# A change to a kernel

A Trainium2 kernel in raw Bass. Each change is traced through the code before it is run; then its result is given, and at the end why.

## The inputs

From the reference program:

~~~python
D_MODEL = 1024
BATCH = 1
SEQ = 256
DEPTH = 2
HEAD_DIM = 64
ROPE_THETA = 500000.0
ROPE_DIM = HEAD_DIM // 4
Q_BLOCK = 128
NORM_EPS = 1e-5
D_FF = -(-8 * D_MODEL // (3 * 256)) * 256
MOBA_HEADS = 8
MOBA_BLOCK = 256
MOBA_TOPK = 3
MOBA_Q = 64
DIFF_HEADS = 4
DIFF_V = 2 * HEAD_DIM
NSA_HEADS = 8
NSA_GROUPS = 2
NSA_CMP_LEN = 32
NSA_CMP_STRIDE = 16
NSA_CMP_HIDDEN = 256
NSA_SEL_BLOCK = 64
NSA_SEL_TOPK = 16
NSA_WINDOW = 512
NSA_FORCE_BONUS = 1e3
MLA_HEADS = 8
MLA_Q_RANK = 256
MLA_KV_RANK = 128
MLA_NOPE = 64
MLA_ROPE = 32
MLA_V = 64
EV_SIZES = [MOBA_HEADS * HEAD_DIM] * 3 + [DIFF_HEADS * 2 * HEAD_DIM] * 2 + [DIFF_HEADS * DIFF_V]
EV_IN = sum(EV_SIZES)
EV_OUT = MOBA_HEADS * HEAD_DIM + DIFF_HEADS * DIFF_V
OD_SIZES = ([NSA_HEADS * HEAD_DIM] + [NSA_GROUPS * HEAD_DIM] * 6 + [NSA_HEADS * 3]
            + [MLA_Q_RANK, MLA_KV_RANK, MLA_ROPE])
OD_IN = sum(OD_SIZES)
OD_OUT = NSA_HEADS * HEAD_DIM + MLA_HEADS * MLA_V
~~~

The reference program's inputs, by name, type and shape:

~~~text
x: float32 [1, 256, 1024]
positions: int32 [1, 256]
attn_norm: float32 [2, 1024]
ffn_norm: float32 [2, 1024]
final_norm: float32 [1024]
ffn_w_gate: float32 [2, 1024, 2816]
ffn_w_up: float32 [2, 1024, 2816]
ffn_w_down: float32 [2, 2816, 1024]
ev_w_in: float32 [1, 1024, 3072]
ev_w_out: float32 [1, 1024, 1024]
diff_lambda_q1: float32 [1, 64]
diff_lambda_k1: float32 [1, 64]
diff_lambda_q2: float32 [1, 64]
diff_lambda_k2: float32 [1, 64]
diff_subln: float32 [1, 128]
od_w_in: float32 [1, 1024, 1720]
od_w_out: float32 [1, 1024, 1024]
nsa_gate_b: float32 [1, 24]
nsa_pe_k: float32 [1, 32, 64]
nsa_pe_v: float32 [1, 32, 64]
nsa_k_w1: float32 [1, 2048, 256]
nsa_k_w2: float32 [1, 256, 64]
nsa_v_w1: float32 [1, 2048, 256]
nsa_v_w2: float32 [1, 256, 64]
mla_q_norm: float32 [1, 256]
mla_w_uq: float32 [1, 256, 768]
mla_kv_norm: float32 [1, 128]
mla_w_ukv: float32 [1, 128, 1024]
~~~

## The kernel

This version passes the check below. Parts that the changes do not touch are left out, as marked.

~~~python
from contextlib import ExitStack
import numpy as np
import concourse.bass as bass
from concourse import mybir
F32 = mybir.dt.float32
F32R = mybir.dt.float32r
I32 = mybir.dt.int32
ALU = mybir.AluOpType
ACT = mybir.ActivationFunctionType
AX = mybir.AxisListType
P = 128
SEQ = 256
NT = SEQ // P
D = 1024
KT = D // P
FF = 2816
NI = FF // 256
HD = 64
NH = 8
NDH = 4
NG = 2
NCMP = SEQ // 16 - 1
NC = NCMP + 1
LQ, LKV, RO, NOPE = 256, 128, 32, 64
MD = NOPE + RO
EPS = 1e-5
THETA = 500000.0
LAMBDA_INIT = 0.8 - 0.6 * float(np.exp(-0.3 * 0))
NEG = -1e30
RING = 3
SLAB = 2048
SCORE_COLS = 3 * P
OD_W = [512, 512, 512, 184]
MLA_ROOM = 6
PI = float(np.float32(np.pi))
TWO_PI_PARTS = (6.28125, 1.93500518798828125e-3, 3.01991598196e-7)
ROUND = 1.5 * 2.0 ** 23
HI_LAG, LO_LAG = 1, 2
TILE_ORDER = [(t, n) for t in range(NT) for n in range(2)]
class Step:
    def __init__(self, kind,
                 acc=None, bank=None, banks=None, base=None, buf=None, chunks=None, combined=None,
                 combined_before=None, diff=None, down_base=None, dst=None, end=None, evac=None,
                 first=None, g0=None, gain=None, gate_wait=None, group=None, h_needed=None,
                 half=None, head=None, hid=None, k=None, k0=None, kts=None, kv=None, last=None,
                 layer=None, m=None, maps=None, n=None, needs=None, out=None, part=None, pt=None,
                 pv_before=None, read=None, ready=None, released=None, free=None, roped=None, s0=None,
                 slab=None, src=None, t=None, t_needed=None, u0=None, uid=None, unit=None,
                 up_wait=None, v_needs=None, what=None, where=None, which=None, width=None,
                 x_needed=None):
        self.kind = kind
        self.acc = acc
        self.bank = bank
        self.banks = banks
        self.base = base
        self.buf = buf
        self.chunks = chunks
        self.combined = combined
        self.combined_before = combined_before
        self.diff = diff
        self.down_base = down_base
        self.dst = dst
        self.end = end
        self.evac = evac
        self.first = first
        self.free = free
        self.g0 = g0
        self.gain = gain
        self.gate_wait = gate_wait
        self.group = group
        self.h_needed = h_needed
        self.half = half
        self.head = head
        self.hid = hid
        self.k = k
        self.k0 = k0
        self.kts = kts
        self.kv = kv
        self.last = last
        self.layer = layer
        self.m = m
        self.maps = maps
        self.n = n
        self.needs = needs
        self.out = out
        self.part = part
        self.pt = pt
        self.pv_before = pv_before
        self.read = read
        self.ready = ready
        self.released = released
        self.roped = roped
        self.s0 = s0
        self.slab = slab
        self.src = src
        self.t = t
        self.t_needed = t_needed
        self.u0 = u0
        self.uid = uid
        self.unit = unit
        self.up_wait = up_wait
        self.v_needs = v_needs
        self.what = what
        self.where = where
        self.which = which
        self.width = width
        self.x_needed = x_needed
class Plan:
    def __init__(self):
        self.steps, self.slabs = [], []
        self.count = {}
        self.bank_free = [None] * 8
        self.bank_fills = [0] * 8
        for b in range(2):
            self.take(b, (("gains_made", "pe_made")[b], 1))
        self.tbank = 0
        self.maps = self.units = 0
    def tick(self, name, n=1):
        self.count[name] = self.count.get(name, 0) + n
        return self.count[name]
    def add(self, kind, **fields):
        s = Step(kind, **fields)
        self.steps.append(s)
        return s
    def take(self, b, release):
        wait, self.bank_free[b] = self.bank_free[b], release
        self.bank_fills[b] += 1
        return (b, wait, self.bank_fills[b])
    def turn(self, release):
        b = 2 + self.tbank % 2
        self.tbank += 1
        return self.take(b, release)
    def slab(self, what, n, *where):
        self.slabs.append(Step("slab", what=what, n=n, where=where, released=None))
        return len(self.slabs) - 1
    def norm(self, k, order):
        self.add("norm", k=k, h_needed=self.count.get("h_ready", 0), chunks=order, n=self.tick("rstd_made"), m=self.tick("msq_made"))
    def x_transposed(self, src, ready, chunks, gain):
        n = self.tick("xlo_made")
        self.tick("xhi_made")
        release = ("xlo_made", n)
        bank = self.take(4 + chunks[0] // 2, release) if src == "h" and chunks[0] >= 4 else self.turn(release)
        self.add("xt", src=src, ready=ready, chunks=chunks, gain=gain, n=n, bank=bank)
        return n
    def projection(self, what, group, width, slabs, banks, x_needed, kts, x0=0, acc="evac_made",
                   x_base=None):
        uses = []
        for t in range(NT):
            uses.append(self.take(banks[t], (acc, self.tick(acc))))
        at = x0
        for i, s in enumerate(slabs):
            last = i == len(slabs) - 1
            for t in range(NT):
                end = t == NT - 1
                if end:
                    self.slabs[s].released = ("filled", uses[t][0], uses[t][2]) if last else \
                        ("slab_used", self.tick("slab_used"))
                self.add("proj", what=what, group=group, width=width, slab=s, t=t, bank=uses[t], kts=kts[i],
                         k0=at, first=i == 0, last=last, end=end, x_needed=x_needed[i], acc=acc, base=x_base)
            at += kts[i]
        return uses
    def transposed(self, kind, **fields):
        n = self.tick("t_made")
        self.add(kind, n=n, bank=self.turn(("t_made", n)), **fields)
        return n
    def ffn(self, layer):
        s0 = len(self.slabs)
        order = [("gate", 0), ("up", 0)]
        for i in range(1, NI):
            order += [("gate", i), ("up", i), ("down", i - 1)]
        order.append(("down", NI - 1))
        st = self.add("ffn", layer=layer, s0=s0, base=NI * layer, down_base=(NI - 1) * layer,
                      g0=self.bank_fills[0], u0=self.bank_fills[1],
                      gate_wait=self.bank_free[0], up_wait=self.bank_free[1])
        for what, i in order:
            s = self.slab(what, SLAB, layer, i)
            rel = {"gate": ("filled", 0, st.g0 + i + 1), "up": ("filled", 1, st.u0 + i + 1),
                   "down": ("down_done", st.down_base + i + 1)}[what]
            self.slabs[s].released = rel
        self.bank_fills[0] += NI
        self.bank_fills[1] += NI
        self.bank_free[0] = ("gated", st.base + NI)
        self.bank_free[1] = ("h_made", st.base + NI)
        st.x_needed = self.count["xlo_made"]
        st.out = [self.take(4 + b, ("h_ready", self.tick("h_ready"))) for b in range(4)]
        self.slabs[-1].released = ("filled", 7, st.out[3][2])
        st.end, st.slab = True, len(self.slabs) - 1
def interleave(*lists):
    keyed = []
    for n, steps in enumerate(lists):
        work = [{"proj": 5, "up": 3}[s.kind] if isinstance(s, Step) else 1 for s in steps]
        done = 0
        for w, s in zip(work, steps):
            keyed.append(((done + w / 2) / sum(work), n, s))
            done += w
    return [s for _, _, s in sorted(keyed, key=lambda k: k[:2])]
def attention_rounds(*groups):
    units = [(name, u, per) for name, n, per in groups for u in range(n)]
    n_units = {name: n for name, n, _ in groups}
    rounds = []
    for r in range(len(units) + 3):
        out = []
        if 2 <= r < len(units) + 2:
            name, u, _ = units[r - 2]
            out.append((name, "turn", u, 0))
        if r >= 3:
            name, u, _ = units[r - 3]
            out.append((name, "value", u, 0))
            if u == n_units[name] - 1:
                out.append((name, "out", 0, 0))
        if r < len(units):
            name, u, per = units[r]
            out += [(name, "scores", u, i) for i in range(per)]
        if 1 <= r < len(units) + 1:
            name, u, per = units[r - 1]
            if per == 2:
                out.append((name, "combine", u, 0))
        rounds.append(out)
    return rounds
def later_splits(steps):
    out, due = [], []
    for i, s in enumerate(steps):
        if s.kind == "ffn":
            out += [Step(kind, slab=k) for _, kind, k in due]
            due = []
        out.append(s)
        if s.kind in ("norm", "xt"):
            continue
        following = steps[i + 1].kind if i + 1 < len(steps) else None
        while due and due[0][0] <= i and following not in ("norm", "xt"):
            _, kind, k = due.pop(0)
            out.append(Step(kind, slab=k))
        if s.end:
            dense = following == "proj"
            due.append((i + (1 if dense else HI_LAG), "split_hi", s.slab))
            due.append((i + (1 if dense else HI_LAG + LO_LAG), "split_lo", s.slab))
            due.sort(key=lambda d: (d[0], d[2]))
    return out
def make_plan():
    p = Plan()
    def read_out(name, banks, maps):
        for b, _, fill in banks:
            assert p.bank_fills[b] == fill
            p.bank_free[b] = ("o_banks_read", p.tick("o_banks_read"))
        read[name] = p.count["o_banks_read"]
        p.add("out", group=name, banks=banks, maps=maps, read=read[name],
              n=p.tick("rstd_made") if name == "diff" else None)
        if name == "cmp":
            p.tick("o_ready")
    read = {}
    def emit(tokens, groups):
        for tok in tokens:
            if isinstance(tok, Step):
                p.steps.append(tok)
                continue
            if callable(tok):
                tok()
                continue
            name, what, u, i = tok
            g = groups[name]
            if what == "scores":
                m = p.maps
                p.maps += 1
                g["maps"].append(m)
                b = m % 2
                p.add("scores", group=name, unit=u, part=i, m=m, bank=p.take(b, ("masked", 2 * (m + 1))),
                      needs=g["needs"])
            elif what == "combine":
                p.add("combine", group=name, unit=u, maps=g["maps"][2 * u:2 * u + 2], n=p.tick("combined"))
            elif what == "turn":
                n_maps = g["per"]
                uid = p.units
                p.units += 1
                g["uids"].append(uid)
                n = p.tick(f"pt_made{uid % 2}")
                p.add("turn", group=name, unit=u, uid=uid, maps=g["maps"][u * n_maps:(u + 1) * n_maps], n=n,
                      bank=p.turn((f"pt_made{uid % 2}", n)), diff=n_maps == 2, pv_before=g_pv.get(uid - 2),
                      combined=u + 1)
            elif what == "value":
                last = u == g["n"] - 1
                if u == 0:
                    g["banks"] = [p.take(4 + t, None) for t in range(NT)]
                uid = g["uids"][u]
                rel = ("filled", 5, g["banks"][1][2]) if last else ("pv_done", p.tick("pv_done"))
                g_pv[uid] = rel
                pt = next(s for s in p.steps if s.kind == "turn" and s.uid == uid)
                p.add("value", group=name, unit=u, uid=uid, pt=pt.n, banks=g["banks"], first=u == 0, last=last,
                      needs=g["v_needs"])
            else:
                read_out(name, g["banks"], g["maps"])
    g_pv = {}
    def group(n, per):
        return {"n": n, "per": per, "maps": [], "uids": [], "needs": None, "v_needs": None}
    evac = {}
    def cut(start):
        made = p.steps[start:]
        del p.steps[start:]
        return made
    def project(key, what, group, width, slabs, banks, x_needed, x_base=None):
        start = len(p.steps)
        p.projection(what, group, width, slabs, banks, x_needed, [4] * len(slabs), x_base=x_base)
        evac[key] = p.count["evac_made"]
        return cut(start)
    def rope_step(what, key, w=16, buf=None):
        def step():
            roped[key] = p.tick("roped")
            p.add("rope", what=what, buf=buf, evac=evac[key], n=roped[key], t_needed=p.count.get("t_made", 0))
        return step
    def qk_turn(g, key, buf, half):
        return lambda: p.transposed("qkt", dst=(g, half), buf=buf, roped=roped[key])
    def now(g):
        def step():
            groups[g]["needs"] = p.count["t_made"]
        return step
    roped = {}
    groups = {"moba": group(NH, 1), "diff": group(NDH, 2), "slc": group(NH, 1), "win": group(NH, 1),
              "mla": group(NH, 1)}
    p.norm(0, TILE_ORDER)
    for j in range(KT // 2):
        p.x_transposed("h", 1, (2 * j, 2 * j + 1), 0)
    ev = {}
    for i, g in enumerate((3, 4, 5, 0, 1, 2)):
        slabs = [p.slab("ev_in", SLAB, g, h) for h in range(2)]
        ev[g] = project(g, "ev_in", g, 512, slabs, (4, 5) if i in (0, 2) else (6, 7), [4, 4], 0 if i == 0 else None)
    groups["diff"]["v_needs"] = evac[5]
    groups["moba"]["v_needs"] = evac[2]
    rounds = attention_rounds(("diff", NDH, 2), ("moba", NH, 1))
    def over(first, last, fill):
        emit(interleave([tok for r in rounds[first:last] for tok in r], fill), groups)
    p.add("first_splits")
    emit(ev[3][:1] + [lambda: p.add("tables")] + ev[3][1:] + ev[4][:2] + [rope_step("nat", 3, buf=0)] + ev[4][2:]
         + ev[5][:1] + [qk_turn(3, 3, 0, 0), rope_step("nat", 4, buf=1)] + ev[5][1:2] + [qk_turn(3, 3, 0, 1)]
         + ev[5][2:3] + [qk_turn(4, 4, 1, 0)] + ev[5][3:] + [qk_turn(4, 4, 1, 1), now("diff")], groups)
    over(0, 4, ev[0] + ev[1][:1] + [rope_step("nat", 0, buf=0)] + ev[1][1:3] + [qk_turn(0, 0, 0, 0)] + ev[1][3:]
         + [qk_turn(0, 0, 0, 1), rope_step("nat", 1, buf=1)] + ev[2][:1])
    emit([qk_turn(1, 1, 1, 0)] + ev[2][1:2] + [qk_turn(1, 1, 1, 1), now("moba")], groups)
    over(4, 6, ev[2][2:])
    over(6, 8, [])
    def head_norm():
        p.add("head_norm", n=p.count["rstd_made"])
        p.tick("o_ready")
    emit([head_norm], groups)
    over(8, 9, [])
    def out_half(what, half, ready):
        base = p.count["xlo_made"]
        before = p.count.get("h_ready", 0)
        turns = [lambda j=j: p.x_transposed("o", ready, (2 * j, 2 * j + 1), None) for j in (2 * half, 2 * half + 1)]
        start = len(p.steps)
        for g in range(2):
            slab = p.slab(what, SLAB, g, half)
            p.projection(what, g, 512, [slab], (6, 7), [base + 2], [4], x0=4 * half, acc="h_ready")
            for s in p.steps[-NT:]:
                s.h_needed = before
        return turns + cut(start)
    def both_halves(first, what, half, ready, last_group, n_ready):
        a = out_half(what, half, ready)
        over(first, len(rounds), a[:-2])
        b = out_half(what, 1 - half, (read[last_group], n_ready))
        emit(a[-2:-1] + b[:1] + a[-1:] + b[1:], groups)
    both_halves(9, "ev_out", 1, (read["diff"], 1), "moba", 1)
    def norm_and_ffn(layer):
        k = 2 * layer + 1
        p.norm(k, [(t, n) for n, t in TILE_ORDER])
        for j in range(KT // 2):
            p.x_transposed("h", k + 1, (2 * j, 2 * j + 1), 16 + 8 * layer)
        p.ffn(layer)
    norm_and_ffn(0)
    p.norm(2, TILE_ORDER)
    base = p.count["xlo_made"]
    for j in range(KT // 2):
        p.x_transposed("h", 3, (2 * j, 2 * j + 1), 8)
    od = {}
    for i, g in enumerate((2, 0, 3, 1)):
        slabs = [p.slab("od_in", 4 * OD_W[g], g, h) for h in range(2)]
        od[g] = project("o%d" % g, "od_in", g, OD_W[g], slabs, (4, 5) if i == 0 else (6, 7),
                        [base + 4, base + 4], base if i == 0 else None)
    def k_turn(which, key):
        return lambda: p.transposed("kdt", which=which, roped=roped[key + "k"], evac=evac[key])
    def k_rope(what, key):
        def step():
            roped[key + "k"] = p.tick("roped")
            p.add("rope", what=what, evac=evac[key], n=roped[key + "k"])
        return step
    def blocks(kv):
        def step():
            n = p.tick("xc_lo_made")
            p.tick("xc_made")
            p.add("blocks", kv=kv, n=n, evac=evac["o1"], bank=p.turn(("xc_made", n)))
        return step
    emit(od[2] + od[0][:1] + [k_rope("kwin", "o2")] + od[0][1:2] + [k_turn(1, "o2")] + od[0][2:]
         + od[3][:1] + [rope_step("nat", "o0", buf=0)] + od[3][1:2] + [qk_turn(6, "o0", 0, 0)] + od[3][2:3]
         + [qk_turn(6, "o0", 0, 1), now("win")] + od[3][3:], groups)
    groups["win"]["v_needs"] = evac["o2"]
    groups["slc"]["v_needs"] = evac["o1"]
    def latents():
        xb = p.count["xlo_made"]
        turns = [lambda: p.x_transposed("latent", 1, (0, 1), 32), lambda: p.x_transposed("latent", 1, (2,), 32)]
        start = len(p.steps)
        uq = p.slab("uq", 2 * 768, 0)
        ukv = p.slab("ukv", 1024, 0)
        for what, s, k0, kts, need in (("uq", uq, 0, 2, xb + 1), ("ukv", ukv, 2, 1, xb + 2)):
            for half in range(2):
                uses = [p.take(6 + t, ("evac_made", p.tick("evac_made"))) for t in range(NT)]
                for t in range(NT):
                    if half and t:
                        p.slabs[s].released = ("filled", 7, uses[t][2])
                    p.add("up", what=what, half=half, slab=s, t=t, bank=uses[t], kts=kts, k0=k0, x_needed=need,
                          end=bool(half and t), acc="evac_made",
                          width=768 if what == "uq" else 1024)
        evac["mla"] = p.count["evac_made"]
        return turns + cut(start)
    rounds = attention_rounds(("win", NH, 1), ("slc", NH, 1), ("mla", NH, 1))
    over(0, 5, [lambda: p.add("gates", evac=evac["o2"])] + od[1][:1]
         + [lambda: p.add("latent_norm", evac=evac["o3"], n=p.tick("rstd_made"), m=p.tick("msq_made"))]
         + od[1][1:])
    ups = latents()
    over(5, 8, [k_rope("kslc", "o1"), ups[0], blocks(0), ups[1], blocks(1), k_turn(0, "o1"), now("slc"), ups[2],
                rope_step("kpe", "o3"), ups[3]])
    def compress(kv):
        def half(h):
            def step():
                if h == 0:
                    c["slabs"] = [p.slab("w1", SLAB, kv, i) for i in range(2)]
                    c["bank"] = p.take(6 + kv, ("he_made", kv + 1))
                p.slabs[c["slabs"][h]].released = ("filled", 6 + kv, c["bank"][2]) if h else \
                    ("slab_used", p.tick("slab_used"))
                p.add("compress", kv=kv, half=h, slab=c["slabs"][h], bank=c["bank"], x_needed=kv + 1, end=True)
            return step
        def turned():
            p.add("hid_turn", kv=kv, bank=p.turn(("hid_read", kv + 1)))
        c = {}
        return [half(0), half(1), turned]
    def gelu(kv):
        return lambda: p.add("gelu", kv=kv, hid=kv + 1)
    def second(kv):
        def step():
            if kv == 0:
                c["n"] = p.tick("kcn_made")
                p.add("second", kv=kv, bank=p.turn(("kcn_made", 1)))
            else:
                p.add("second", kv=kv, bank=p.turn(("vbd_made", 1)))
        c = {}
        return step
    def c_rope():
        roped["kc"] = p.tick("roped")
        p.add("rope", what="kcmp", n=roped["kc"])
    def c_turn():
        n2 = p.tick("t_made")
        p.add("kcmp", roped=roped["kc"], n=n2, bank=p.turn(("t_made", n2)))
    def c_scores():
        p.add("cscores", t_needed=p.count["t_made"], bank=p.take(6, ("c_masked", 1)))
    def c_probs():
        p.add("cturn", bank=p.turn(("pct_made", 1)))
    def c_values():
        b4 = [p.take(6 + t, None) for t in range(NT)]
        p.add("cvalue", banks=b4)
        read_out("cmp", b4, [])
    def mla_turn(h):
        def step():
            free = None
            if h >= MLA_ROOM:
                s = next(s for s in p.steps if s.kind == "scores" and s.group == "mla" and s.unit == h - MLA_ROOM)
                free = ("filled", s.bank[0], s.bank[2])
            p.transposed("mqkt", head=h, roped=roped["mla"], free=free)
            groups["mla"]["needs"] = p.count["t_made"]
        return step
    groups["mla"]["v_needs"] = evac["mla"]
    k_layer, v_layer = compress(0), compress(1)
    over(8, 10, ups[4:])
    over(10, 12, [rope_step("qpe", "mla")] + k_layer[:2] + [mla_turn(0)] + k_layer[2:])
    over(12, 14, v_layer[:1] + [gelu(0), mla_turn(1)] + v_layer[1:2] + [second(0)])
    over(14, 16, v_layer[2:] + [c_rope, mla_turn(2), gelu(1), c_turn, mla_turn(3)])
    over(16, 18, [second(1), mla_turn(4), c_scores, mla_turn(5)])
    over(18, 20, [c_probs, mla_turn(6), c_values, mla_turn(7)])
    both_halves(20, "od_out", 0, (read["cmp"], 2), "mla", 2)
    norm_and_ffn(1)
    p.norm(4, TILE_ORDER)
    p.steps = later_splits(p.steps)
    return p
def build(nc, t_in, out):
    plan = make_plan()
    steps, slabs = plan.steps, plan.slabs
    n_slabs = len(slabs)
    with ExitStack() as ctx:
        def sb(name, shape, dt=F32):
            return ctx.enter_context(nc.sbuf_tensor(name, shape, dt))
        raw = [sb(f"raw{i}", [P, SLAB]) for i in range(RING)]
        whi = [sb(f"whi{i}", [P, SLAB], F32R) for i in range(RING)]
        wlo = [sb(f"wlo{i}", [P, SLAB], F32R) for i in range(RING)]
        h = sb("h", [P, NT, D])
        o = sb("o", [P, NT, D])
        xhi = sb("xhi", [P, KT, SEQ], F32R)
        xlo = sb("xlo", [P, KT, SEQ], F32R)
        nat = sb("nat", [P, 2, NT, 512])
        qk = sb("qk", [P, 4, 4, SEQ])
        vals = sb("vals", [P, 2, NT, 512])
        vnsa = sb("vnsa", [P, 2, NT, P])
        nat2 = sb("nat2", [P, NT, 4, NG, 2, HD])
        kd = sb("kd", [P, 2, NG, SEQ])
        masked = sb("masked", [P, 2, SCORE_COLS])
        prob = sb("prob", [P, 4, SCORE_COLS])
        comb = sb("comb", [P, 2, SCORE_COLS])
        pt = sb("pt", [P, 2, SCORE_COLS])
        n_maps = plan.maps
        nmax = sb("nmax", [P, 2 * n_maps])
        sums = sb("sums", [P, 2 * n_maps])
        rinv = sb("rinv", [P, 2 * n_maps])
        coef = sb("coef", [P, NT, NH])
        rope_a = sb("rope_a", [P, NT, NH, RO])
        rope_b = sb("rope_b", [P, NT, NH, RO])
        otmp = sb("otmp", [P, 512])
        xc = sb("xc", [P, 16, NG, NC])
        xcs = sb("xcs", [P, 16, 4 * NG * NC], F32R)
        fold = sb("fold", [P, NG * NC])
        hid = sb("hid", [P, 2, NG * NC])
        hid2 = sb("hid2", [P, 2, NG * NC])
        hid3 = sb("hid3", [P, 2, NG * NC])
        hk = sb("hk", [P, 2, NG * NC])
        hv = sb("hv", [P, 2, NH, NC])
        kcn = sb("kcn", [NG * NC, 2, HD])
        kct = sb("kct", [P, NG, 2, NC])
        vbd = sb("vbd", [P, NH, HD])
        cs = sb("cs", [P, NT, NH, NC])
        cmx = sb("cmx", [P, NT * NH])
        csum = sb("csum", [P, NT * NH])
        pct = sb("pct", [P, NT, P])
        gate = sb("gate", [P, NT, NH * 3])
        lat = sb("lat", [P, NT, LQ + LKV])
        lats = comb[:, :, :].rearrange("p a n -> p (a n)").rearrange("p (t n) -> p t n", t=NT)
        kpe = sb("kpe", [P, NT, RO])
        def room(flat, d):
            return flat[:, 0:NT * NH * d].rearrange("p (t h d) -> p t h d", t=NT, h=NH)
        qm = room(nat[:, :, :, :].rearrange("p b t n -> p (b t n)"), MD)
        km = room(nat2[:, :, :, :, :, :].rearrange("p t w g u d -> p (t w g u d)"), MD)
        vm = room(vals[:, 0].rearrange("p t n -> p (t n)"), HD)
        free = masked[:, :, :].rearrange("p a n -> p (a n)"), prob[:, :, :].rearrange("p a n -> p (a n)")
        dg = free[0][:, 0:NT * P].rearrange("p (t n) -> p t n", t=NT)
        th, ga, hf = free[0][:, 0:512], free[1][:, 0:512], free[1][:, 512:1024]
        flat = xcs[:, :, :].rearrange("p j n -> p (j n)")
        hhi, hlo = flat[:, 0:512], flat[:, 512:1024]
        he = vals[:, 1, 0, 0:256]
        ident = sb("ident", [P, P])
        tri = sb("tri", [P, SCORE_COLS])
        cmask = sb("cmask", [P, NT, NC])
        cvalid = sb("cvalid", [P, NT, NC])
        bdm = sb("bdm", [P, NH])
        invf = sb("invf", [P, 16])
        mhalf = sb("mhalf", [P, 8])
        posi = sb("posi", [P, 3], I32)
        posf = sb("posf", [P, 3])
        ang = sb("ang", [P, 3, 16])
        turns = sb("turns", [P, 3, 16])
        red = sb("red", [P, 2, 3, 16])
        trig = sb("trig", [P, 2, 3, 16])
        cc8 = sb("cc8", [P, 3, 16])
        sn8 = sb("sn8", [P, 3, 16])
        cc16 = sb("cc16", [P, 3, 32])
        sn16 = sb("sn16", [P, 3, 32])
        grow = sb("grow", [35, P])
        gains = sb("gains", [P, 35])
        perow = sb("perow", [32, 2, 2, HD])
        pet = sb("pet", [P, 2, 32])
        w2 = sb("w2", [P, 2, 2, HD])
        gfin = sb("gfin", [P, D])
        subln = sb("subln", [P, 2 * HD])
        gateb = sb("gateb", [P, NH * 3])
        lqk = sb("lqk", [P, 4, HD])
        lam = sb("lam", [P, 4])
        ssq = sb("ssq", [P, 8])
        msq = sb("msq", [P, 8])
        rstd = sb("rstd", [P, 8])
        def mla_qk(head, which):
            slot = 4 + 2 * (head % MLA_ROOM) + which
            return qk[0:MD, slot // 4, slot % 4, :]
        psum = [ctx.enter_context(nc.psum_tensor(f"bank{b}", [P, 512], F32)) for b in range(8)]
        sem = {n: ctx.enter_context(nc.semaphore(n)) for n in (
            "x0_landed", "x1_landed", "small_landed", "hi_made", "slab_used", "ssq_made", "rstd_made", "msq_made",
            "diag_made", "gains_landed", "gains_made", "ident_made", "pe_made", "xhi_made", "xlo_made", "evac_made", "roped", "t_made", "masked", "exped", "pt_made0",
            "pt_made1", "pv_done", "o_banks_read", "o_ready", "combined", "tanh_made", "gated", "h_made",
            "hhi_made", "hlo_made", "down_done", "h_ready", "dve_step", "pool_step", "posi_cleared", "consts_made", "angles_made",
            "sin_made", "lam_dots", "lam_exp", "xc_made",
            "xch_made", "xc_lo_made", "he_made", "head_squares", "kcn_made", "vbd_made", "gelu_in", "gelu_th", "gelu_out", "hid_read",
            "c_masked", "c_centred", "c_exped", "c_ready", "pct_made", "gate_in", "gate_th", "gates_made",
            "lat_made", "kpe_spread", "fin_made", "stored")}
        filled = [ctx.enter_context(nc.semaphore(f"filled{b}")) for b in range(8)]
        lo_made = [ctx.enter_context(nc.semaphore(f"lo_made{i}")) for i in range(RING)]
        landed = [ctx.enter_context(nc.semaphore(f"landed{i}")) for i in range(RING)]
        block = ctx.enter_context(nc.Block())
        def wait(eng, what):
            if what is None:
                return
            if what[0] == "filled":
                eng.wait_ge(filled[what[1]], what[2])
            else:
                eng.wait_ge(sem[what[0]], what[1])
        prob_free, comb_free = {}, {}
        for st in steps:
            if st.kind == "turn":
                turned = ("filled", st.bank[0], st.bank[2])
                for m in st.maps:
                    prob_free[m] = ("combined", st.combined) if st.diff else turned
                if st.diff:
                    comb_free[st.unit] = turned
        def bank_filled(eng, bank):
            eng.wait_ge(filled[bank[0]], bank[2])
        def tiles(ap):
            return ap.rearrange("(k p) n -> p k n", p=P)
        ev_in, ev_out = tiles(t_in["ev_w_in"][0]), tiles(t_in["ev_w_out"][0])
        od_in, od_out = tiles(t_in["od_w_in"][0]), tiles(t_in["od_w_out"][0])
        w_gate = [tiles(t_in["ffn_w_gate"][l]) for l in range(2)]
        w_up = [tiles(t_in["ffn_w_up"][l]) for l in range(2)]
        w_down = [tiles(t_in["ffn_w_down"][l]) for l in range(2)]
        w1 = [tiles(t_in[n][0]) for n in ("nsa_k_w1", "nsa_v_w1")]
        def slab_source(s):
            what, w = s.what, s.where
            if what in ("ev_in", "ev_out", "od_out"):
                v = {"ev_in": ev_in, "ev_out": ev_out, "od_out": od_out}[what]
                return v[:, 4 * w[1]:4 * w[1] + 4, 512 * w[0]:512 * (w[0] + 1)]
            if what == "od_in":
                return od_in[:, 4 * w[1]:4 * w[1] + 4, 512 * w[0]:512 * w[0] + OD_W[w[0]]]
            if what == "w1":
                return w1[w[0]][:, 8 * w[1]:8 * w[1] + 8, :]
            if what == "uq":
                return tiles(t_in["mla_w_uq"][0])
            if what == "ukv":
                return tiles(t_in["mla_w_ukv"][0])
            return ffn_source(what, *w)
        def ffn_source(what, layer, i):
            if what == "gate":
                return w_gate[layer][:, :, bass.ds(256 * i, 256)]
            if what == "up":
                return w_up[layer][:, :, bass.ds(256 * i, 256)]
            return w_down[layer][:, bass.ds(2 * i, 2), :]
        def parts(tile, k, n):
            return tile[:, 0:k * n].rearrange("p (k n) -> p k n", k=k)
        n_gains, n_small = 4, 17
        def pool_splits(k):
            if k < RING or k >= n_slabs or slabs[k - RING].what == "down":
                return False
            return slabs[k].what in ("ev_in", "od_in", "uq") or slabs[k].what == "w1" and slabs[k].where[1] == 0
        @block.sync
        def _(sp):
            x = t_in["x"][0].rearrange("(t p) d -> p t d", p=P)
            for t in range(NT):
                sp.dma_start(h[:, t, :], x[:, t, :]).then_inc(sem[f"x{t}_landed"], 16)
            def load(slot, source, n, k, split):
                if split is not None:
                    sp.wait_ge(lo_made[slot], split)
                sp.dma_start(parts(raw[slot], k, n // k), source).then_inc(landed[slot], 16)
            def small_loads():
                loads = [
                    (gfin[:, :], t_in["final_norm"].partition_broadcast(P)),
                    (subln[:, :], t_in["diff_subln"][0].partition_broadcast(P)),
                    (gateb[:, :], t_in["nsa_gate_b"][0].partition_broadcast(P)),
                ]
# ... lines 656 to 670 left out
                for g in range(NG):
                    sp.dma_start(posi[g * NC:g * NC + NCMP, 2:3], ends,
                                   allow_slow_non_contiguous=True).then_inc(sem["small_landed"], 16)
                assert len(loads) + 2 * NT == n_small
            ffn_at = {s.s0: s for s in steps if s.kind == "ffn"}
            s = 0
# ... lines 677 to 681 left out
                    def ffn_slab(k, what, i, split):
                        load((s0 + k) % RING, ffn_source(what, lyr, i), SLAB, 2 if what == "down" else KT, split)
# ... lines 684 to 702 left out
        def _(pool):
            step = [0]
            def made(ins):
                step[0] += 1
                ins.then_inc(sem["pool_step"], 1)
# ... lines 708 to 714 left out
            def root(st, n):
                if st.kind != "out":
                    pool.wait_ge(sem["msq_made"], st.m)
                pool.tensor_tensor(rstd[:, 0:n], msq[:, 0:n], mhalf[:, 0:n], ALU.pow).then_inc(sem["rstd_made"], 1)
# ... lines 719 to 739 left out
            for st in steps[1:]:
                if st.kind == "norm":
                    root(st, NT)
                elif st.kind == "out" and st.group == "diff":
                    pool.wait_ge(sem["head_squares"], 1)
                    made(pool.tensor_scalar(msq[:, 0:NT * NDH], ssq[:, 0:NT * NDH], 1.0 / (2 * HD), EPS, ALU.mult,
# ... lines 746 to 768 left out
            def twice(c):
                v = b[:, c:c + P].rearrange("p (g d) -> p g d", g=NG).unsqueeze(2)
                return v.broadcast_to([P, NG, 2, HD])
# ... lines 772 to 780 left out
        def score_operands(group, unit, part):
            if group == "mla":
                return mla_qk(unit, 0), mla_qk(unit, 1), MD ** -0.5
            if group == "diff":
                lo = 64 * part
                return qk[lo:lo + HD, 2, unit, :], qk[lo:lo + HD, 3, unit, :], HD ** -0.5
            lo = 64 * (unit % 2)
            q = qk[lo:lo + HD, 0, unit // 2, :]
            if group == "moba":
                return q, qk[lo:lo + HD, 1, unit // 2, :], HD ** -0.5
            return q, kd[lo:lo + HD, 0 if group == "slc" else 1, unit // 4, :], HD ** -0.5
        def value_operand(group, unit, kt):
            if group == "mla":
                return vm[:, kt, unit, :]
            if group == "diff":
                return vals[:, 1, kt, unit * P:(unit + 1) * P]
            if group == "moba":
                return vals[:, 0, kt, unit * HD:(unit + 1) * HD]
            g = unit // 4
            return vnsa[:, 0 if group == "slc" else 1, kt, g * HD:(g + 1) * HD]
        def source(name):
            return {"h": h, "o": o, "latent": lats}[name]
        def t_dst(st):
            if st.kind == "qkt":
                g, half = st.dst
                row = {0: 0, 1: 1, 3: 2, 4: 3, 6: 0}[g]
                return qk[:, row, 2 * half:2 * half + 2, :]
            return kd[:, st.which]
        def split_hi(act, slot, rounds_wait, n):
            act.wait_ge(landed[slot], rounds_wait)
            nc.scalar.activation(whi[slot][:, 0:n], raw[slot][:, 0:n], ACT.Copy).then_inc(sem["hi_made"], 1)
        def split_lo(dve, slot, count, n):
            dve.wait_ge(sem["hi_made"], count)
            nc.vector.tensor_tensor(wlo[slot][:, 0:n], raw[slot][:, 0:n], whi[slot][:, 0:n].bitcast(F32),
                                    ALU.subtract).then_inc(lo_made[slot], 1)
        @block.tensor
        def _(pe):
            def turn(dst, src, rows=P):
                return nc.tensor.transpose(dst, src, ident[0:rows, 0:rows])
            def three(dst, a, b, first, last):
                nc.tensor.matmul(dst, a[0], b[0], start=first, stop=False)
                nc.tensor.matmul(dst, a[1], b[0], start=False, stop=False)
                return nc.tensor.matmul(dst, a[0], b[1], start=False, stop=last)
# ... lines 824 to 854 left out
            for st in steps:
# ... lines 856 to 864 left out
                        pe.wait_ge(sem["o_banks_read"], st.ready[0])
# ... lines 866 to 946 left out
                    pe.wait_ge(sem["t_made"], st.needs)
# ... lines 948 to 951 left out
                elif st.kind == "turn":
                    b, w, _ = st.bank
                    if st.diff:
                        pe.wait_ge(sem["combined"], st.combined)
                        src = comb[:, st.unit % 2, :]
# ... lines 957 to 1024 left out
                    pe.wait_ge(sem["t_made"], st.t_needed)
# ... lines 1026 to 1055 left out
                    def body(i, first):
                        gate_or_up(0, (s0 + 2) % RING, i + (s0 - 1) // RING + 1, sem["gated"], i + base)
                        gate_or_up(1, s0 % RING, i + s0 // RING + 1, sem["h_made"], i + base)
                        down((s0 + 1) % RING, i + (s0 + 1) // RING + 1, i + base, first, False)
# ... lines 1060 to 1066 left out
        def _(act):
            A = nc.scalar.activation
# ... lines 1069 to 1076 left out
            def next_split(k):
                s = k + RING
                if s < n_slabs:
                    wait(act, slabs[k].released)
                    split_hi(act, s % RING, 16 * (s // RING + 1), slabs[s].n)
            for st in steps:
# ... lines 1083 to 1111 left out
                            act.wait_ge(sem["t_made"], 2 * (st.group + 1))
# ... lines 1113 to 1122 left out
                        .then_inc(sem["t_made"], 1)
# ... lines 1124 to 1128 left out
                    A(mla_qk(st.head, 1), b[0:MD, SEQ:], ACT.Copy).then_inc(sem["t_made"], 1)
# ... lines 1130 to 1141 left out
                elif st.kind == "scores":
# ... lines 1143 to 1145 left out
                    for t, cols in ((0, slice(0, P)), (1, slice(P, 3 * P))):
                        act.wait_ge(sem["masked"], 2 * m + t + 1)
                        A(prob[:, m % 4, cols], masked[:, m % 2, cols], ACT.Exp, bias=nmax[:, 2 * m + t:2 * m + t + 1],
                          scale=-1.0, accum_out=sums[:, 2 * m + t:2 * m + t + 1]).then_inc(sem["exped"], 1)
                elif st.kind == "turn" and st.diff:
                    bank_filled(act, st.bank)
                    wait(act, st.pv_before)
# ... lines 1153 to 1186 left out
                    last.then_inc(sem["t_made"], 1)
# ... lines 1188 to 1195 left out
                elif st.kind == "gates":
                    act.wait_ge(sem["gate_in"], 1)
                    A(gate[:, :, :], gate[:, :, :], ACT.Tanh, scale=0.5).then_inc(sem["gate_th"], 1)
                elif st.kind == "out" and st.group == "diff":
                    act.wait_ge(sem["o_banks_read"], st.read)
                    junk = [comb[:, 0, :], comb[:, 1, :], otmp[:, :]]
                    for j in range(NT * NDH):
# ... lines 1203 to 1208 left out
                    def tanh(i):
                        act.wait_ge(filled[0], i + (g0 + 1))
                        if not isinstance(i, int) or base + i > 0:
                            act.wait_ge(sem["gated"], i + base)
                        A(th[:, :], psum[0][:, :], ACT.Tanh, scale=0.5).then_inc(sem["tanh_made"], 1)
                    def hidden(i):
                        act.wait_ge(sem["h_made"], i + (base + 1))
                        A(hhi[:, :], hf[:, :], ACT.Copy).then_inc(sem["hhi_made"], 1)
# ... lines 1217 to 1240 left out
        def _(dve):
            V = nc.vector
            step = [0]
            def link(ins):
                step[0] += 1
                ins.then_inc(sem["dve_step"], 1)
                dve.wait_ge(sem["dve_step"], step[0])
            def next_split(k):
                s = k + RING
                if s < n_slabs and not pool_splits(s):
                    split_lo(dve, s % RING, s + 1, slabs[s].n)
            def to_root(src, scales):
                for c0, c1, scale in scales:
                    last = V.tensor_scalar(msq[:, c0:c1], src[:, c0:c1], scale, EPS, ALU.mult, ALU.add)
                last.then_inc(sem["msq_made"], 1)
# ... lines 1256 to 1262 left out
                def per_head(t):
                    return t.unsqueeze(2).broadcast_to(shape[:3] + [t.shape[-1]])
# ... lines 1265 to 1268 left out
            for st in steps:
# ... lines 1270 to 1365 left out
                        dve.wait_ge(sem["t_made"], st.t_needed)
# ... lines 1367 to 1399 left out
                elif st.kind == "turn":
                    if not st.diff:
                        bank_filled(dve, st.bank)
                        wait(dve, st.pv_before)
                        V.tensor_copy(pt[:, st.uid % 2, :], psum[st.bank[0]][:, 0:SCORE_COLS])\
                            .then_inc(sem[f"pt_made{st.uid % 2}"], 1)
                elif st.kind == "out":
                    bank_filled(dve, st.banks[0])
                    bank_filled(dve, st.banks[1])
                    if st.group == "diff":
                        ob = o[:, :, 512:1024]
                        for t in range(NT):
                            last = V.tensor_copy(ob[:, t, :], psum[st.banks[t][0]][:, :])
                            last.then_inc(sem["o_banks_read"], 1)
                        continue
                    if st.group == "cmp":
                        src = csum[:, :].rearrange("p (t h) -> p t h", t=NT)
                    else:
# ... lines 1418 to 1421 left out
                    link(V.reciprocal(coef[:, :, :], coef[:, :, :]))
                    branch = {"cmp": 0, "slc": 1, "win": 2}.get(st.group)
                    if branch is not None:
                        dve.wait_ge(sem["gates_made"], 1)
                        gv = gate[:, :, :].rearrange("p t (h b) -> p t h b", b=3)[:, :, :, branch]
                        link(V.tensor_tensor(coef[:, :, :], coef[:, :, :], gv, ALU.mult))
                    lo = 512 if st.group == "mla" else 0
                    for t in range(NT):
                        v = psum[st.banks[t][0]][:, :].rearrange("p (h d) -> p h d", d=HD)
                        c = coef[:, t].unsqueeze(2).broadcast_to([P, NH, HD])
                        if st.group in ("slc", "cmp"):
                            V.tensor_tensor(otmp[:, :].rearrange("p (h d) -> p h d", d=HD), v, c, ALU.mult)\
                                .then_inc(sem["o_banks_read"], 1)
                            dve.wait_ge(sem["o_banks_read"], st.read - NT + t + 1)
                            add = V.tensor_tensor(o[:, t, 0:512], o[:, t, 0:512], otmp[:, :], ALU.add)
                            if st.group == "cmp" and t == NT - 1:
                                add.then_inc(sem["o_ready"], 1)
                            else:
                                link(add)
                        else:
                            V.tensor_tensor(o[:, t, lo:lo + 512].rearrange("p (h d) -> p h d", d=HD), v, c, ALU.mult)\
                                .then_inc(sem["o_banks_read"], 1)
                    dve.wait_ge(sem["o_banks_read"], st.read)
                elif st.kind == "head_norm":
                    dve.wait_ge(sem["rstd_made"], st.n)
# ... lines 1447 to 1533 left out
                    def gated(i):
                        dve.wait_ge(sem["tanh_made"], i + (base + 1))
                        V.scalar_tensor_tensor(ga[:, :], th[:, :], 1.0, psum[0][:, :], ALU.add, ALU.mult)\
                            .then_inc(sem["gated"], 1)
                    def hidden(i):
                        dve.wait_ge(filled[1], i + (u0 + 1))
                        dve.wait_ge(sem["gated"], i + (base + 1))
                        V.scalar_tensor_tensor(hf[:, :], ga[:, :], 0.5, psum[1][:, :], ALU.mult, ALU.mult)\
                            .then_inc(sem["h_made"], 1)
                    def hidden_lo(i):
                        dve.wait_ge(sem["hhi_made"], i + (base + 1))
                        V.tensor_tensor(hlo[:, :], hf[:, :], hhi[:, :].bitcast(F32), ALU.subtract)\
                            .then_inc(sem["hlo_made"], 1)
                    def body(i, more=True):
                        r = i * RING
                        gated(i)
                        if more or s0 - 1 + 3 * i + RING < n_slabs:
                            split_lo(dve, (s0 + 2) % RING, r + (s0 - 1 + RING + 1), SLAB)
                        hidden(i)
                        if more or s0 + 3 * i + RING < n_slabs:
                            split_lo(dve, (s0 + 3) % RING, r + (s0 + RING + 1), SLAB)
                        hidden_lo(i)
                        if more or s0 + 1 + 3 * i + RING < n_slabs:
                            split_lo(dve, (s0 + 4) % RING, r + (s0 + 1 + RING + 1), SLAB)
# ... lines 1558 to 1573 left out
_INS = ["x", "positions", "attn_norm", "ffn_norm", "final_norm", "ffn_w_gate", "ffn_w_up", "ffn_w_down", "ev_w_in",
# ... lines 1575 to 1577 left out
def kernel(**inputs):
# ... lines 1579 to 1582 left out
    for name in _INS:
        a = np.ascontiguousarray(inputs[name])
        arrays[f"in_{name}"] = a
        aps[name] = nc.dram_tensor(f"in_{name}", a.shape, mybir.dt.from_np(a.dtype), kind="ExternalInput").ap()
    out = nc.dram_tensor("out", (1, SEQ, D), F32, kind="ExternalOutput").ap()
# ... lines 1588 to 1591 left out
~~~

## The check

Each version is built for the chip and then run in the instruction-level simulator with its race detector on. The run must end, and the outputs must be finite and agree with the reference within bounds. A version can fail by a data race, a semaphore race, a deadlock, NaN or inf, wrong values, a read of memory that it has not written, or a refusal by the build. The simulator fills memory that was never written with NaN and refuses most reads of bytes that still belong to an earlier tile.

## Change 1, to the kernel above

~~~diff
--- before.py
+++ after.py
@@ -36,6 +36,7 @@
 TWO_PI_PARTS = (6.28125, 1.93500518798828125e-3, 3.01991598196e-7)
 ROUND = 1.5 * 2.0 ** 23
 HI_LAG, LO_LAG = 1, 2
+TURN_LAG = 3
 TILE_ORDER = [(t, n) for t in range(NT) for n in range(2)]
 class Step:
     def __init__(self, kind,
@@ -198,13 +199,13 @@
     units = [(name, u, per) for name, n, per in groups for u in range(n)]
     n_units = {name: n for name, n, _ in groups}
     rounds = []
-    for r in range(len(units) + 3):
+    for r in range(len(units) + TURN_LAG + 1):
         out = []
-        if 2 <= r < len(units) + 2:
-            name, u, _ = units[r - 2]
+        if TURN_LAG <= r < len(units) + TURN_LAG:
+            name, u, _ = units[r - TURN_LAG]
             out.append((name, "turn", u, 0))
-        if r >= 3:
-            name, u, _ = units[r - 3]
+        if r > TURN_LAG:
+            name, u, _ = units[r - TURN_LAG - 1]
             out.append((name, "value", u, 0))
             if u == n_units[name] - 1:
                 out.append((name, "out", 0, 0))
@@ -335,12 +336,12 @@
          + [qk_turn(0, 0, 0, 1), rope_step("nat", 1, buf=1)] + ev[2][:1])
     emit([qk_turn(1, 1, 1, 0)] + ev[2][1:2] + [qk_turn(1, 1, 1, 1), now("moba")], groups)
     over(4, 6, ev[2][2:])
-    over(6, 8, [])
+    over(6, 6 + TURN_LAG, [])
     def head_norm():
         p.add("head_norm", n=p.count["rstd_made"])
         p.tick("o_ready")
     emit([head_norm], groups)
-    over(8, 9, [])
+    over(6 + TURN_LAG, 7 + TURN_LAG, [])
     def out_half(what, half, ready):
         base = p.count["xlo_made"]
         before = p.count.get("h_ready", 0)
@@ -357,7 +358,7 @@
         over(first, len(rounds), a[:-2])
         b = out_half(what, 1 - half, (read[last_group], n_ready))
         emit(a[-2:-1] + b[:1] + a[-1:] + b[1:], groups)
-    both_halves(9, "ev_out", 1, (read["diff"], 1), "moba", 1)
+    both_halves(7 + TURN_LAG, "ev_out", 1, (read["diff"], 1), "moba", 1)
     def norm_and_ffn(layer):
         k = 2 * layer + 1
         p.norm(k, [(t, n) for n, t in TILE_ORDER])
~~~

### Trace

1. Hunks in order.
   - Hunk 1 adds `TURN_LAG = 3`.
   - Hunk 2, in `attention_rounds`: the turn of unit u moves from round u+2 to u+3 and its value (and "out") from u+3 to u+4, and there is one more round. Touched, among others: `prob`, `comb`, `pt`, `o`, PSUM banks 2/3 (turns), 4/5 (values), `pt_made*`, `pv_done`, `o_banks_read`.
   - Hunk 3: `over(6, 8)` becomes `over(6, 9)` and `over(8, 9)` becomes `over(9, 10)`, around `head_norm`.
   - Hunk 4: the even `both_halves` starts at 10. The odd layer's slices, `over(0, 5)` up to `over(18, 20)` and `both_halves(20, ...)`, keep their numbers.

2. `prob[:, m % 4]`: are four slots enough at lag 3? For one-map groups, scores of unit r write the slot of unit r-4, whose turn is in round r-1. That is one round earlier, and `prob_free[m]` is its "filled" count. For diff units, scores of unit r reuse the slots of unit r-2, freed by `("combined", st.combined)`, and the combine of r-2 sits in round r-1. At the border, map 8 (round 4) follows map 4 (diff unit 2, combined in round 3), and map 12 (round 8) follows map 8 (unit 4, turned in round 7). Four slots suffice.

3. `comb[:, unit % 2]`: the combine of unit u is in round u+1, and the turn of u-2 is now also in round u+1. Within a round the turn is appended first and combine last, so PE's turn precedes in program order and `comb_free` names its fill. PE's turn of u-2 waits `combined` u-1, already made in round u. There is no cycle.

4. `pt[:, uid % 2]`: the turn of uid is in round uid+3 and the value of uid-2 in round uid+2. `g_pv.get(uid - 2)` is therefore set when the turn is emitted and is not None after the first two. The reuse stays guarded.

5. Even layer. Diff values are in rounds 4 to 7, with out in round 7. Moba value 0 is in round 8 and takes banks 4/5 with the `o_banks_read` release set by `read_out`; the fills match the assertion because nothing else takes 4/5 between. `head_norm` comes after round 8, after the diff out. The junk writes to `comb` by ACT follow the diff unit 3 turn of round 6. `both_halves(10, ..., 1, (read["diff"], 1), ...)` reads the upper half of `o` after `head_norm`. Its moba out is in round 15, the last of 16, and `read["moba"]` exists before the second half. This layer was adapted consistently.

6. Odd layer: 24 units, 28 rounds. Win value 0 is in round 4 and win out in round 11. Slc is units 8 to 15: first value in round 12, out in round 19 (before the change, 18). Mla value 0 is in round 20, out in round 27. Score rounds do not move, so the `mla_turn` search for earlier scores is unaffected. Win out overwrites `o[:, t, 0:512]` and must precede the adds of slc and cmp; round 11 is well ahead of both.

7. Does the slc out still come before the cmp out? `over(18, 20)` interleaves rounds 18 and 19 with `[c_probs, mla_turn(6), c_values, mla_turn(7)]`. All weights are 1, so keys are (i + 0.5)/length.
   - Before the change the seven tokens were turn, value slc 7, out slc, scores 18, turn, value mla 0, scores 19; the out was at 2.5/7 = 0.357 and `c_values` at 2.5/4 = 0.625. Slc came first.
   - After the change they are turn slc 7 (0.071), value slc 6 (0.214), scores 18 (0.357), turn mla 0 (0.5), value slc 7 (0.643), out slc (0.786), scores 19 (0.929). The fill is at 0.125, 0.375, 0.625, 0.875.
   - The emitted order is now: ... `mla_turn(6)`, turn mla 0, `c_values` (cvalue and out cmp), value slc 7, out slc, `mla_turn(7)`, scores 19.
   
   The two outs have swapped.

8. What does the swap cost? The final signal for the lower half of `o` is attached to cmp only: `if st.group == "cmp" and t == NT - 1: add.then_inc(sem["o_ready"], 1)`. The slc adds go through `link(add)`, which increments `dve_step`, a semaphore for DVE itself. The consumer is `both_halves(20, "od_out", 0, (read["cmp"], 2), "mla", 2)`: half 0 transposes `o` chunks 0 to 3, columns 0:512, with `ready` equal to the cmp `o_banks_read` count and, as the pair indicates, `o_ready` 2. `read["cmp"]` is now ticked before the two slc counts. Both conditions are met before DVE does `V.tensor_tensor(o[:, t, 0:512], o[:, t, 0:512], otmp[:, :], ALU.add)` for slc.

9. Is the first half-0 transpose ordered behind those adds by something else? Rounds 20 to 27 give 20 tokens. `a[:-2]` is two transposes and two proj steps of weight 5, sum 12. The first transpose has key 0.5/12 = 0.042, after turn mla 1 (0.025) and before value mla 0 (0.075). So the later wait of value mla 0 on banks 4/5 cannot help.
   PE work after value slc 7 is `mla_turn(7)`, scores 19, turn mla 1, xt (0,1). Their bank waits:
   - `mla_turn(7)`: its turn bank was last used by `mla_turn(6)`, released by `t_made` from ACT.
   - Scores 19: `masked` of the unit two earlier, in DVE order before the slc out.
   - Turn mla 1: the bank of turn mla 0, released by `pt_made` of that turn, which precedes the slc out on DVE. Its probabilities were scored in round 17.
   - xt (0,1): the bank of `mla_turn(7)`, released by `t_made`. On ACT that step lies before the exps of scores 19, the first ACT work there that waits for DVE beyond the slc out.
   
   None leads back to the slc adds.

10. Check of the second transpose: its bank was turn mla 1's, released by a DVE copy issued after the slc out, whose last add was waited on by `link`. Chunks 2,3 are thus covered, while chunks 0,1 (columns 0:256) are not. Part of the PE loop (lines 857 to 863) is not printed, but the step carries only the `src`, `ready`, `chunks`, `gain`, `n` and `bank` fields, and its printed wait is `pe.wait_ge(sem["o_banks_read"], st.ready[0])`; no field holds the slc count. The Trainium skill's overview page says engines run independently and are ordered only by semaphores, so program position gives no order between PE and DVE.

11. Remaining places. The cmp out computes with its own `st.read - NT + t + 1`, and ticks and DVE order agree, so no hang. Bank 6/7 releases come from cmp's own count, which stays right. The cmp add on `o` follows win out. Mla out writes columns 512:1024, read only by half 1, whose `ready` is `read["mla"]`.

12. Weighing: the swap of slc out and cmp out is fixed at build time. PE's transpose of `o` columns 0:256 reads bytes that DVE's slc adds write, with no path between them. If the timing falls badly, the output also lacks the slc contribution, but the detector should meet the unordered pair first. The forecast is a data race on `o`.

Verdict before the run: it fails with a data race (chance of passing: 4 in 100).

### Result

The version failed with a data race.

~~~text
RaceCondition: Single-core race (core 0)
WRITE(o) without proper synchronization with prior op READ(o) which is PE instruction #2425, but this WRITE is only synchronized with PE instructions through #2415.
Prior Instruction I-2291 :  PE Matmult wait:S[t_made]>=21 out=[dt.float32@bank2_set:[[512, 128], [1, 128]]] in=[dt.float32@ident_set:[[128, 128], [1, 128]], dt.float32@o_set:[[2048, 128], [1, 128]]] start_tensor_calc=True stop_tensor_calc=True is_transpose=True tile_size=(128, 128) tile_position=(0, 0) 
Current Instruction I-4393 : DVE TensorTensor wait:S[o_banks_read]>=9 out=[dt.float32@o_set:[[2048, 128], [1, 512]]] in=[dt.float32@o_set:[[2048, 128], [1, 512]], dt.float32@otmp_set:[[512, 128], [1, 512]]] op=AluOpType.add  update:S[dve_step]++1
~~~

## Trying a fix

Steps 7 to 10 found it. The DVE add into `o` waits `o_banks_read`>=9, slc's t=0 count after diff, moba, win and cmp took 8. PE #2425 already transposed `o`; DVE knows PE only through #2415. `c_values` must again follow the slc out.

~~~diff
--- before.py
+++ after.py
@@ -473,5 +473,5 @@
     over(14, 16, v_layer[2:] + [c_rope, mla_turn(2), gelu(1), c_turn, mla_turn(3)])
     over(16, 18, [second(1), mla_turn(4), c_scores, mla_turn(5)])
-    over(18, 20, [c_probs, mla_turn(6), c_values, mla_turn(7)])
+    over(18, 20, [c_probs, mla_turn(6), mla_turn(7), c_values])
     both_halves(20, "od_out", 0, (read["cmp"], 2), "mla", 2)
     norm_and_ffn(1)
~~~

`c_values` now has key 0.875, behind the slc out at 0.786, so slc takes counts 7 and 8, cmp takes 9 and 10, and `o_ready` 2 follows every add. `mla_turn(7)` moves to 0.625; its slot was last read by mla scores 1 in round 17, and its bank is released by `t_made` of `mla_turn(6)`. Banks 6 and 7 keep their order. Rounds 20 to 27, which the stopped run may not have covered, carry the remaining risk. Chance of passing: 90 in 100.

The patched version passed the check.

The pass confirms that emitting the slc out before `c_values` closes the race; the patched version was not run on a chip. It cures the fault and keeps `TURN_LAG = 3`. What it gives up is the earlier place of `c_values`, ahead of value slc 7. The order still rests on 0.786 < 0.875: `TURN_LAG` 4 would put the slc out in round 20, so an explicit emit after that out would be firmer.

## Why change 1 failed

The deciding rule is the one the trace takes from the Trainium skill's overview: engines run in parallel and only semaphores order them. Before the change the slc adds came first in DVE's order, each waited for by `link`, so cmp's single `o_ready` covered both branches. A chip could be harmed too, since PE may transpose sums lacking the slc branch (not run).

The trace in hindsight. The forecast was right. Steps 7 and 8 decided it: the swapped outs, and `o_ready` attached to cmp alone. Step 9's claim that the first transpose's bank is released by `mla_turn(7)` fits the printed wait on `t_made` 21, which is that turn's count.

Step 3 has one false number: "waits `combined` u-1, already made in round u". Count u-1 is the combine of unit u-2, which sits in round u-1; the conclusion stands.

Step 10 leaned on left-out PE lines in saying that no other wait covers slc. The message settles that doubt for the reported pair. The split between chunks 0,1 and chunks 2,3 is not shown by the message.

To carry over. When a change shifts one list that is interleaved by position with another, recompute the merged order. Where two accumulations share a buffer and only one signals readiness, check that the signalling one is still emitted last, or that the reader waits for both.
